# Gated S5, GLA and LRU branches with output projections and final norm

A Trainium2 kernel in Tile, and a series of changes to it. Each change is traced through the code, then its result is given.

The kernel normalises 784 token columns, projects them through `w_in`, runs the branches `branch_s5`, `branch_gla` and `branch_lru`, and spills their outputs to `yspill`. The operands of the large projections are split into `hi` and `lo` parts and TensorE adds three products in PSUM banks of the pools `psA` (`pm`, four slots) and `psB` (`br`, four slots). While the branches keep the vector engine busy, `tick` inserts `merge_tile` calls, which project one gate block and store its sigmoid in `gspill`; `strassen` makes most of the other gate blocks. The end loops multiply the branch projections by the gates, apply `w_o`, add the residual `z` and scale by the final norm. Tracked dependencies between tile accesses order the engines, and a tile that finds no free slot of its tag waits until the last access to an earlier tile of its tag is done.

## The inputs

The reference program's inputs, by name, type and shape:

~~~text
x_prompt: float32 [1, 512, 2048]
x_sample: float32 [1, 256, 2048]
meta_tokens: float32 [16, 2048]
norm_g: float32 [1, 2048]
w_in: float32 [1, 2048, 10784]
s5_lam_re: float32 [1, 2, 32, 64]
s5_lam_im: float32 [1, 2, 32, 64]
s5_log_step: float32 [1, 2, 32]
s5_b_re: float32 [1, 32, 64, 16]
s5_b_im: float32 [1, 32, 64, 16]
s5_c_re: float32 [1, 2, 32, 16, 64]
s5_c_im: float32 [1, 2, 32, 16, 64]
s5_d: float32 [1, 512]
s5_w_glu: float32 [1, 512, 512]
s5_b_glu: float32 [1, 512]
gla_w_gate_up: float32 [1, 2, 16, 256]
gla_b_gate: float32 [1, 2, 256]
gla_norm_g: float32 [1, 512]
conv_w: float32 [1, 4, 1024]
conv_b: float32 [1, 1024]
lru_w_a: float32 [1, 2, 8, 128, 128]
lru_b_a: float32 [1, 2, 1024]
lru_w_x: float32 [1, 2, 8, 128, 128]
lru_b_x: float32 [1, 2, 1024]
lru_lam: float32 [1, 2, 1024]
w_out_a: float32 [1, 512, 2048]
w_out_b: float32 [1, 512, 2048]
w_out_c: float32 [1, 1024, 2048]
w_o: float32 [1, 2048, 2048]
final_norm_g: float32 [2048]
~~~

## The kernel

This version passes the check below. Parts that the changes do not touch are left out, as marked.

~~~python
import math
import numpy as np
import concourse.bass as bass
from concourse import mybir
F32 = mybir.dt.float32
F32R = mybir.dt.float32r
I32 = mybir.dt.int32
AF = mybir.ActivationFunctionType
ALU = mybir.AluOpType
PSUM = bass.MemoryType.PSUM
DRAM = bass.MemoryType.DRAM
NM, NP_, NS = 16, 512, 256
T = NM + NP_ + NS
NT = NP_ + NS
KT = 16
EPS = 1e-6
HT = T // 2
HN = NT // 2
MAGIC = 12582912.0
BQ = None
FILLS = (9, 9, 9, 12, 20, 20, 14, 14)
SCRATCH = 1024
SPLITN = 12
NY = 8
VERBOSE = False
PRIO = 0
NST = 14
def rev(ap):
    l = [list(x) for x in ap.ap]
    st, n = l[-1]
    l[-1] = [-st, n]
    return bass.AP(ap.tensor, ap.offset + st * (n - 1), l)
class Paced:
    def __init__(self, eng):
        self.eng, self.us = eng, 0.0
    def __getattr__(self, name):
        f = getattr(self.eng, name)
        def call(*a, **k):
            out = k.get("out", a[0] if a else None)
            n = math.prod(out.shape[1:])
            fast = name in ("tensor_scalar", "tensor_copy", "memset")
            self.us += 0.065 + n * (0.00055 if fast else 0.00625 if name == "reciprocal" else 0.00104)
            return f(*a, **k)
        return call
def build(tc, A, out_p, out_s, dbg=None):
    nc = tc.nc
    V, S, PE, SP, G = Paced(nc.vector), nc.scalar, nc.tensor, nc.sync, nc.gpsimd
    dbg = dbg or {}
    def dump(name, ap):
        if name in dbg:
            S.dma_start(dbg[name], ap)
    cst = tc.alloc_tile_pool(name="cst", bufs=1)
    act = tc.alloc_tile_pool(name="act", bufs=1)
    wp = tc.alloc_tile_pool(name="wp", bufs=3)
    drm = tc.alloc_tile_pool(name="drm", bufs=1, space=DRAM)
    gspill = drm.tile([16, 128, 3, NT], F32, name="gspill")
    yspill = drm.tile([16, 128, NT], F32, name="yspill")
    xnorm = drm.tile([16, 128, NT], F32, name="xnorm")
    small = cst.tile([128, A["small"].shape[1]], F32, name="small")
    S.dma_start(small[:], A["small"])
    ones = cst.tile([128, 128], F32, name="ones")
    V.memset(ones[:], 1.0)
    cvals = cst.tile([128, 4], F32, name="cvals")
# ... lines 64 to 67 left out
    ident = cst.tile([128, 128], F32, name="ident")
    def col(name, i, n=1):
        o = SMALL[name][0] + i
        return small[:, o:o + n]
    def split(hi, lo, raw):
        S.activation(out=hi, in_=raw, func=AF.Copy)
        return V.tensor_tensor(out=lo, in0=raw, in1=hi.bitcast(F32), op=ALU.subtract)
    def load_w(src, shape=(128, 8, 128), eng=None, raws=None):
        raw = raws() if raws else wp.tile(list(shape), F32, name="raw", bufs=2)
        with tc.high_priority(offset=PRIO):
            (eng or SP).dma_start(raw[:], src)
        hi = wp.tile(list(shape), F32R, name="hi")
        lo = wp.tile(list(shape), F32R, name="lo")
        with tc.high_priority(offset=PRIO):
            split(hi[:], lo[:], raw[:])
        return hi, lo
    psA = tc.alloc_tile_pool(name="psA", bufs=4, space=PSUM)
    psB = tc.alloc_tile_pool(name="psB", bufs=4, space=PSUM)
    xh, xl = [], []
    gp = tc.alloc_tile_pool(name="gp", bufs=2)
    xin = tc.alloc_tile_pool(name="xin", bufs=8)
    acc = xin.tile([128, T], F32, name="acc", bufs=1)
    rstd = xin.tile([128, T], F32, name="rstd", bufs=1)
    def follow(ins, before):
        tc.add_manual_dep(ins.ins, before.ins.name, mybir.DependencyInfo(
            mybir.DependencyClass.NoSync, mybir.DependencyReason.DATA), reason="order")
    last = {}
    def load_x(k):
        xr = xin.tile([128, T], F32, name="xr")
        h = act.tile([128, T], F32R, name=f"h{k}")
        l = act.tile([128, T], F32R, name=f"l{k}")
# ... lines 99 to 108 left out
    def stat_x(k, xr):
        if k == 0:
            S.activation(out=acc[:], in_=xr[:], func=AF.Square)
        else:
            sq = xin.tile([128, T], F32, name="sq", bufs=2)
            S.activation(out=sq[:], in_=xr[:], func=AF.Square)
            V.tensor_tensor(out=acc[:], in0=acc[:], in1=sq[:], op=ALU.add)
    def rsqrt_newton(r, v, tmp):
        V.tensor_tensor(out=tmp, in0=r, in1=r, op=ALU.mult)
        V.tensor_tensor(out=tmp, in0=tmp, in1=v, op=ALU.mult)
        V.tensor_scalar(out=tmp, in0=tmp, scalar1=-0.5, scalar2=1.5, op0=ALU.mult, op1=ALU.add)
        V.tensor_tensor(out=r, in0=r, in1=tmp, op=ALU.mult)
    def make_rstd(bank):
        v = xin.tile([128, T], F32, name="v", bufs=1)
        tmp = xin.tile([128, T], F32, name="tmp", bufs=1)
        for h in range(2):
            sl = slice(h * HT, (h + 1) * HT)
            PE.matmul(bank[h][:, :HT], ones[:], acc[:, sl], start=True, stop=True)
            V.tensor_scalar(out=v[:, sl], in0=bank[h][:, :HT], scalar1=1.0 / 2048, scalar2=EPS,
                            op0=ALU.mult, op1=ALU.add)
            S.activation(out=tmp[:, sl], in_=v[:, sl], func=AF.Ln)
            S.activation(out=rstd[:, sl], in_=tmp[:, sl], func=AF.Exp, scale=-0.5)
            rsqrt_newton(rstd[:, sl], v[:, sl], tmp[:, sl])
    def proj_mm(ps, hi, lo, hk, n0, nw):
        for k in range(8):
            kt = hk * 8 + k
            for j, (w, xx) in enumerate(((hi, xh), (hi, xl), (lo, xh))):
                for h in range(2):
                    PE.matmul(ps[h][:, :nw], w[:, k, :], xx[kt][:, n0 + h * nw:n0 + (h + 1) * nw],
                              start=(kt == 0 and j == 0), stop=(kt == 15 and j == 2))
    def normalise(k):
        xr = xin.tile([128, T], F32, name="xr")
        SP.dma_start(xr[:], A["xT"][:, k, :])
        V.scalar_tensor_tensor(out=xr[:], in0=xr[:], scalar=col("norm_g", k), in1=rstd[:], op0=ALU.mult, op1=ALU.mult)
        split(xh[k][:], xl[k][:], xr[:])
        S.dma_start(xnorm[k], xr[:, NM:])
    def proj(ci, n0):
        nw = (T - n0) // 2
        ps = []
        for h in range(2):
            pm = psA.tile([128, 512], F32, name="pm")
            ps.append(pm)
        u = V.us
        for hk in range(2):
            hi, lo = load_w(A["w_in"][ci, :, hk * 8:(hk + 1) * 8, :])
            proj_mm(ps, hi, lo, hk, n0, nw)
        if ci < 36:
            credit(V.us - u)
        return ps
    def evac(dst, ps, n0, func=AF.Copy, scale=1.0):
        nw = (T - n0) // 2
        for h in range(2):
            S.activation(out=dst[:, h * nw:(h + 1) * nw], in_=ps[h][:, :nw], func=func, scale=scale)
    merges = list(enumerate(MERGES[:48 - 2 * NST]))
    fill = [0.0, FILLS[0]]
    def merge_tile():
        i, (d, b) = merges.pop(0)
        merge_out(proj(36 + i, NM), d, b)
    def merge_out(ps, d, b):
        g = gp.tile([128, NT], F32, name="g")
        evac(g[:], ps, NM, AF.Sigmoid)
        S.dma_start(gspill[d, :, b, :], g[:])
    def tick(us=0):
        while V.us - fill[0] >= fill[1] and merges:
            u = V.us
            merge_tile()
            fill[0] += fill[1] + V.us - u
    def credit(us):
        fill[0] = min(fill[0] + us + fill[1], V.us + fill[1])
    def bank(pool, name):
        t = pool.tile([128, 512], F32, name=name)
        return t
    turn = [0]
    def next_bank():
        turn[0] += 1
        return bank(psB, "br") if (turn[0] - 1) % 4 < 2 else bank(psA, "pm")
    ps0 = [bank(psA, "pm") for i in range(4)]
    gr = xin.tile([128, 16, 32], F32, name="gr", bufs=1)
    glr = xin.tile([128, T], F32, name="glr", bufs=1)
    gs = xin.tile([128, 16, 64], F32R, name="gs", bufs=1)
    xr = {0: load_x(0)}
    for hk in range(2):
        w01 = [[wp.tile([128, 8, 128], dt, name=nm, **kw) for dt, nm, kw in (
            (F32, "raw", {"bufs": 2}), (F32R, "hi", {}), (F32R, "lo", {}))] for i in range(2)]
        for c0, c1 in ((0, 1), (1, 8)) if hk == 0 else ((0, 8),):
            if c0:
                xr[1] = load_x(1)
            for i, (raw, hi, lo) in enumerate(w01):
                SP.dma_start(raw[:, c0:c1], A["w_in"][i, :, hk * 8 + c0:hk * 8 + c1, :])
                split(hi[:, c0:c1], lo[:, c0:c1], raw[:, c0:c1])
        for k in range(8):
            kt = hk * 8 + k
            stat_x(kt, xr[kt] if kt in xr else load_x(kt))
            for t, (raw, hi, lo) in enumerate(w01):
                for j, (w, xx) in enumerate(((hi, xh), (hi, xl), (lo, xh))):
                    for h in range(2):
                        PE.matmul(ps0[2 * t + h][:, :HT], w[:, k, :], xx[kt][:, h * HT:(h + 1) * HT],
# ... lines 206 to 221 left out
    ud = drm.tile([512, 8, T // 8], F32, name="ud")
    global BQ
    BQ = S
    def spill_u(n, ps):
        ut = xin.tile([128, 8, T // 8], F32, name="sq", bufs=2)
        uv = ut[:].rearrange("p i q -> p q i")
        for h in range(2):
            V.tensor_tensor(out=uv[:, h * HT // 8:(h + 1) * HT // 8, :],
                            in0=ps[h][:, :HT].rearrange("p (q i) -> p q i", i=8),
                            in1=rstd[:, h * HT:(h + 1) * HT].rearrange("p (q i) -> p q i", i=8), op=ALU.mult)
        SP.dma_start(ud[n * 128:(n + 1) * 128], ut[:])
    spill_u(0, ps0[:2])
    ps3 = proj(3, 0)
    spill_u(1, ps0[2:4])
    for h in range(2):
        sl = slice(h * HT, (h + 1) * HT)
        V.tensor_tensor(out=glr[:64, sl], in0=psg[h][:64, :HT], in1=rstd[:64, sl], op=ALU.mult)
    glrd = drm.tile([64, T], F32, name="glrd")
    S.dma_start(glrd[:], glr[:64, :])
    spill_u(2, ps0[4:])
    for k in range(SPLITN):
        normalise(k)
    ws = [load_w(A["w_in"][36, :, hk * 8:(hk + 1) * 8, :]) for hk in range(2)]
    for k in range(SPLITN, 16):
        normalise(k)
    pm = [bank(psA, "pm") for h in range(2)]
    for hk in range(2):
        proj_mm(pm, *ws[hk], hk, NM, HN)
    merge_out(pm, *merges.pop(0)[1])
    spill_u(3, ps3)
    merge_tile()
    xin.release()
    def pace(i):
        if VERBOSE:
            print("merges left", len(merges))
        fill[:] = [V.us if i in (0, 6, 7) else fill[0], FILLS[i]]
    E = dict(locals())
    branch_s5(E)
    pace(6)
    branch_gla(E)
    pace(7)
    branch_lru(E)
    pace(7)
    yh, yl = strassen(E)
    gp.release()
    mpool = tc.alloc_tile_pool(name="mpool", bufs=1, reuse_waits="tile")
    bp = tc.alloc_tile_pool(name="bp", bufs=2, reuse_waits="tile")
    for k in range(NY, 16):
        yr = bp.tile([128, NT], F32, name="yr", bufs=6)
        SP.dma_start(yr[:], yspill[k])
        h = act.tile([128, NT], F32R, name=f"h{k}")
        l = act.tile([128, NT], F32R, name=f"l{k}")
        split(h[:], l[:], yr[:])
        yh.append(h)
        yl.append(l)
    m = []
    for d in range(16):
        ws = [load_w(A["w_out"][d, :, hk * 8:(hk + 1) * 8, :]) for hk in range(2)]
        mt = mpool.tile([128, NT], F32, name=f"m{d}")
        for b, ks in enumerate((range(0, 4), range(4, 8), range(8, 16))):
            gt = bp.tile([128, NT], F32, name="gt", bufs=4)
            SP.dma_start(gt[:], gspill[d, :, b, :])
            ps = []
            for h in range(2):
                ps.append(next_bank())
            for k in ks:
                hi, lo = ws[k // 8]
                for j, (w, yy) in enumerate(((hi, yh), (hi, yl), (lo, yh))):
                    for h in range(2):
                        PE.matmul(ps[h][:, :HN], w[:, k % 8, :], yy[k][:, h * HN:(h + 1) * HN],
                                  start=(k == ks[0] and j == 0), stop=(k == ks[-1] and j == 2))
            for h in range(2):
                sl = slice(h * HN, (h + 1) * HN)
                if b == 0:
                    V.tensor_tensor(out=mt[:, sl], in0=ps[h][:, :HN], in1=gt[:, sl], op=ALU.mult)
                else:
                    V.tensor_tensor(out=gt[:, sl], in0=ps[h][:, :HN], in1=gt[:, sl], op=ALU.mult)
                    V.tensor_tensor(out=mt[:, sl], in0=mt[:, sl], in1=gt[:, sl], op=ALU.add)
        m.append(mt)
        dump(f"m{d}", mt[:])
    bp.release()
    mh, ml = [], []
    for k in range(16):
        h = act.tile([128, NT], F32R, name=f"h{k}")
        l = act.tile([128, NT], F32R, name=f"l{k}")
        split(h[:], l[:], m[k][:])
        mh.append(h)
        ml.append(l)
    def z_matmul(po, t, k, hi, lo, kk):
        ts = slice(t * 128, (t + 1) * 128)
        for j, (mm, w) in enumerate(((mh, hi), (mh, lo), (ml, hi))):
            PE.matmul(po[:], mm[k][:, ts], w[:, kk, :], start=(k == 0 and j == 0), stop=(k == 15 and j == 2))
    def z_add(po, t, cb):
        cs = slice(cb * 512, (cb + 1) * 512)
        V.tensor_tensor(out=z[t][:, cs], in0=po[:], in1=z[t][:, cs], op=ALU.add)
        junk = fp.tile([128, 512], F32, name="junk")
        S.activation(out=junk[:], in_=z[t][:, cs], func=AF.Square, accum_out=ssq[:, t, cb:cb + 1])
        if cb < 3:
            V.tensor_tensor(out=z[t][:, cs], in0=z[t][:, cs], in1=fg[:, cs], op=ALU.mult)
        if cb == 2:
            V.tensor_reduce(out=ssq[:, t, 4:5], in_=ssq[:, t, 0:3], axis=mybir.AxisListType.X, op=ALU.add)
            V.tensor_scalar(out=ssq[:, t, 4:5], in0=ssq[:, t, 4:5], scalar1=1.0 / 2048, scalar2=EPS,
                            op0=ALU.mult, op1=ALU.add)
    def load_wo(cb, k2, raws=None):
        return load_w(A["w_o"][cb, :, k2 * 2:(k2 + 1) * 2, :], (128, 2, 512), raws=raws)
    def raws():
        t = fp.tile([128, 2, 512], F32, name="lraw", bufs=4)
        return t
    def z_out(t):
        st = fp.tile([128, 4], F32, name="st", bufs=6)
        part = ssq[:, t, 4:5]
        S.activation(out=st[:, 1:2], in_=ssq[:, t, 3:4], func=AF.Sqrt, scale=1.0 / 2048, bias=part)
        V.scalar_tensor_tensor(out=st[:, 0:1], in0=ssq[:, t, 3:4], scalar=1.0 / 2048, in1=part,
                               op0=ALU.mult, op1=ALU.add)
        V.reciprocal(out=st[:, 2:3], in_=st[:, 1:2])
        rsqrt_newton(st[:, 2:3], st[:, 0:1], st[:, 3:4])
        dst = out_p[t * 128:(t + 1) * 128, :] if t < 4 else out_s[(t - 4) * 128:(t - 3) * 128, :]
        h1, h2, h3 = slice(0, 1024), slice(1024, 1536), slice(1536, 2048)
        V.scalar_tensor_tensor(out=z[t][:, h3], in0=z[t][:, h3], scalar=st[:, 2:3], in1=fg[:, h3],
                               op0=ALU.mult, op1=ALU.mult)
        S.activation(out=z[t][:, h1], in_=z[t][:, h1], func=AF.Copy, scale=st[:, 2:3])
        V.tensor_scalar(out=z[t][:, h2], in0=z[t][:, h2], scalar1=st[:, 2:3], scalar2=None, op0=ALU.mult)
        SP.dma_start(dst[:, h3], z[t][:, h3])
        SP.dma_start(dst[:, h2], z[t][:, h2])
        S.dma_start(dst[:, h1], z[t][:, h1])
    def z_block(cb):
        po = [next_bank() for t in range(6)]
        for k2 in range(8):
            hi, lo = load_wo(cb, k2)
            for kk in range(2):
                for t in range(6):
                    z_matmul(po[t], t, k2 * 2 + kk, hi, lo, kk)
        return po
    po = z_block(0)
    mpool.release()
    zp = tc.alloc_tile_pool(name="zp", bufs=1, reuse_waits="tile")
    fp = tc.alloc_tile_pool(name="fp", bufs=2, reuse_waits="tile")
    z = []
    for t in range(6):
        zt = zp.tile([128, 2048], F32, name=f"z{t}")
        SP.dma_start(zt[:], A["xtok"][t * 128:(t + 1) * 128, :])
        z.append(zt)
    fg = fp.tile([128, 2048], F32, name="fg", bufs=1)
    SP.dma_start(fg[:], A["final_g"].to_broadcast([128, 2048]))
    ssq = fp.tile([128, 6, 5], F32, name="ssq", bufs=1)
    for cb in range(3):
        for t in range(6):
            z_add(po[t], t, cb)
        if cb < 2:
            po = z_block(cb + 1)
    done = []
    for t0 in (0, 2, 4):
        po = [next_bank() for t in range(2)]
        ws = []
        for k2 in range(8):
            ws.append(load_wo(3, k2, raws))
            if t0 < 4 or k2 < 5:
                for kk in range(2):
                    for t in range(2):
                        z_matmul(po[t], t0 + t, k2 * 2 + kk, *ws[k2], kk)
            if k2 == 3 and done:
                for p, t in done:
                    z_add(p, t, 3)
                    z_out(t)
        if t0 == 4:
            for t in range(2):
                for k in range(10, 16):
                    z_matmul(po[t], t0 + t, k, *ws[k // 2], k % 2)
        done = [(po[t], t0 + t) for t in range(2)]
    for p, t in done:
        z_add(p, t, 3)
        z_out(t)
    fp.release()
    zp.release()
    psB.release()
    psA.release()
    drm.release()
    wp.release()
    act.release()
    cst.release()
def branch_s5(E):
    nc, tc, A = E["nc"], E["tc"], E["A"]
    V, S, PE, SP, G = E["V"], E["S"], E["PE"], E["SP"], E["G"]
    col, split, proj, tick, pace, psB, drm, dump, ident, ud = (E[k] for k in (
        "col", "split", "proj", "tick", "pace", "psB", "drm", "dump", "ident", "ud"))
    NG, L, NQ, NE = 32, 8, T // 8, 8
    WQ = 193
    TT = lambda o, x, y, op: V.tensor_tensor(out=o, in0=x, in1=y, op=op)
    STT = lambda o, x, s_, y, o0, o1: V.scalar_tensor_tensor(out=o, in0=x, scalar=s_, in1=y, op0=o0, op1=o1)
    TS = lambda o, x, s1, o0, s2=None, o1=None: V.tensor_scalar(
        out=o, in0=x, scalar1=s1, scalar2=s2, op0=o0, **({"op1": o1} if o1 is not None else {}))
    add, sub, mul = ALU.add, ALU.subtract, ALU.mult
    kd = drm.tile([NE, 128, 240], F32, name="kd")
    yd = drm.tile([512, L, 96], F32, name="yd")
    sp = tc.alloc_tile_pool(name="s5", bufs=1, reuse_waits="tile")
    U = sp.tile([128, NG, NQ], F32, name="U")
    W = sp.tile([128, NG, WQ], F32, name="W")
    Ap = sp.tile([128, 9, 2, 64], F32, name="Ap")
    CAr = sp.tile([128, 9, 64], F32, name="CAr")
    A8 = sp.tile([128, 2, 4, NG], F32, name="A8")
    Gt = sp.tile([128, 8, 2, 64], F32, name="Gt")
    bt = sp.tile([128, NE, 2, 4, 16], F32, name="bt")
    SP.dma_start(bt[:], A["s5_b"])
    pp = tc.alloc_tile_pool(name="s5p", bufs=1, reuse_waits="tile")
    pace(0)
    prm = pp.tile([128, 3, 64], F32, name="prm")
    E["follow"](SP.dma_start(prm[:], A["s5_p"]), E["last"]["load"])
    udv = ud[:].rearrange("(g c) i q -> i c g q", c=16)
    for i in range(L):
        SP.dma_start(U[i * 16:(i + 1) * 16], udv[L - 1 - i])
    lr, li, ls = prm[:, 0, :], prm[:, 1, :], prm[:, 2, :]
    tt = [pp.tile([128, 64], F32, name=f"tt{i}")[:] for i in range(10)]
    dt, th, mag, n1, r, z, sn, cs, b1, b2 = tt
    def rnd(o, x):
        TS(o, x, MAGIC, add)
        TS(o, o, MAGIC, sub)
# ... lines 438 to 450 left out
    STT(sn, sn, 1.0, r, add, mul)
    TS(cs, z, 2.443315711809948e-5, mul)
    STT(cs, cs, -1.388731625493765e-3, z, add, mul)
    STT(cs, cs, 4.166664568298827e-2, z, add, mul)
    STT(cs, cs, -0.5, z, add, mul)
    TS(cs, cs, 1.0, add)
# ... lines 457 to 491 left out
    def cmul(o, x, y, k):
        t1 = pp.tile([128, 8, 64], F32, name="ct1")
        t2 = pp.tile([128, 8, 64], F32, name="ct2")
        TT(t1[:, :k], x[0], y[0], mul)
        TT(t2[:, :k], x[1], y[1], mul)
        TT(o[0], t1[:, :k], t2[:, :k], sub)
        TT(t1[:, :k], x[0], y[1], mul)
        TT(t2[:, :k], x[1], y[0], mul)
        TT(o[1], t1[:, :k], t2[:, :k], add)
# ... lines 501 to 520 left out
    def coef(tab, base, kstep, k0, nk):
        ap = tab
        return bass.AP(ap.tensor, ap.offset + base, [list(ap.ap[0]), [1, 4], [kstep, nk], [0, 16]])
    bb = tc.alloc_tile_pool(name="s5x", bufs=2, reuse_waits="tile")
    def chunk_basis(e, d):
        bv = [bt[:, e, i].unsqueeze(2).to_broadcast([128, 4, 8, 16]) for i in range(2)]
        ba = bb.tile([128, 4, 8, 16], F32, name="ba")
        tb = bb.tile([128, 4, 8, 16], F32, name="tb", bufs=1)
# ... lines 529 to 533 left out
        ps = psB.tile([128, 512], F32, name="br")
        for g in range(4):
            PE.transpose(ps[:, g * 128:(g + 1) * 128], ba[:, g].rearrange("p i c -> p (i c)"), ident[:])
        et = bb.tile([128, 4, 128], F32, name="et")
        S.copy(out=et[:], in_=ps[:].rearrange("p (g n) -> p g n", g=4))
        return e, d, et
    def chunk_in(e, d, et):
        ps = psB.tile([128, 512], F32, name="br")
        for g in range(4):
            PE.matmul(ps[:, g * NQ:(g + 1) * NQ], et[:, g, :], U[:, e * 4 + g, :], start=True, stop=True)
        gs, pv = slice(e * 4, (e + 1) * 4), ps[:, :4 * NQ].rearrange("p (g q) -> p g q", g=4)
        if d == 0:
            S.copy(out=W[:, gs, 97:193], in_=pv[:, :, 1:97])
            S.copy(out=W[:, gs, 0:1], in_=pv[:, :, 0:1])
        else:
            S.copy(out=W[:, gs, 2:97], in_=rev(pv[:, :, 3:98]))
    pace(1)
    basis = chunk_basis(0, 0)
    for i in range(1, 2 * NE):
        nxt = chunk_basis(i // 2, i % 2)
        chunk_in(*basis)
        basis = nxt
        tick(2.5)
    chunk_in(*basis)
    bb.release()
    swap = [(i + 16) % 32 for i in range(32)]
    def advance(src, dst, r, n):
        w0 = W[:, 0, 0:1]
        prev, cur = (bass.AP(w0.tensor, w0.offset + q, [list(w0.ap[0]), [64, n], [WQ, NG]]) for q in (src, dst))
        pr = [sp.tile([128, 3, NG], F32, name=f"sc{i}", bufs=1)[:, :n] for i in range(2)]
        V.stream_shuffle(out=pr[0], in_=prev, mask=swap)
        TT(pr[1], prev, A8[:, 0, r:r + n, :], mul)
        TT(pr[0], pr[0], A8[:, 1, r:r + n, :], mul)
        TT(cur, cur, pr[1], add)
        TT(cur, cur, pr[0], add)
    pace(2)
    V.memset(W[:, :, 1:2], 0.0)
    V.memset(W[:, :, 33:34], 0.0)
    advance(0, 97, 2, 1)
    V.tensor_copy(out=W[:, :, 161:162], in_=W[:, :, 97:98])
    for q in range(63):
        if q < 31:
            advance(33 + q, 34 + q, 1, 3)
        elif q == 31:
            advance(33 + q, 34 + q, 1, 2)
        else:
            advance(q - 31, q - 30, 0, 3)
        tick()
    bb = tc.alloc_tile_pool(name="s5y", bufs=2, reuse_waits="tile")
    def within(e):
        ct = bb.tile([128, 2, 2, 4, 16], F32, name="ct")
        BQ.dma_start(ct[:], A["s5_c"][:, e])
        ca, kb = [], []
        for d in range(2):
            c = bb.tile([128, 4, 9, 16], F32, name=f"ca{d}", bufs=3)
            tb = bb.tile([128, 4, 9, 16], F32, name="tc", bufs=1)
            cv = [ct[:, i, d].unsqueeze(2).to_broadcast([128, 4, 9, 16]) for i in range(2)]
            o = d * 32 + e * 4
            s1, s2 = (64, 128) if d == 0 else (-64, -128)
            o1, o2 = (0, 0) if d == 0 else (8 * 64, 8 * 128)
            TT(c[:], coef(CAr[:], o + o1, s1, 0, 9), cv[0], mul)
            TT(tb[:], coef(Ap[:], o + o2 + 64, s2, 0, 9), cv[1], mul)
            TT(c[:], c[:], tb[:], sub)
            ca.append(c)
            b0 = bb.tile([128, 5, 16], F32, name=f"b0{d}", bufs=1)
            b1_ = bb.tile([128, 4, 16], F32, name="b1")
            g0 = Gt[:, 0, 0, o:o + 4].unsqueeze(2).to_broadcast([128, 4, 16])
            g1 = Gt[:, 0, 1, o:o + 4].unsqueeze(2).to_broadcast([128, 4, 16])
            V.memset(b0[:, 4, :], 0.0)
            TT(b0[:, :4], bt[:, e, 0], g0, mul)
            TT(b1_[:], bt[:, e, 1], g1, mul)
            TT(b0[:, :4], b0[:, :4], b1_[:], add)
            kb.append(b0)
        ps = psB.tile([128, 512], F32, name="br")
        for g in range(4):
            rows = slice(32 * g, 32 * g + 32)
            for d in range(2):
                PE.matmul(ps[rows, d * 128:(d + 1) * 128], kb[d][:, g:g + 2, :],
                          ca[d][:, g, d:d + 8, :], start=True, stop=True)
        kt = bb.tile([128, 240], F32, name="kt")
        S.copy(out=kt[:, 0:128], in_=ps[:, 128:256])
        S.copy(out=kt[:, 128:240], in_=ps[:, 16:128])
        TT(kt[:, 112:128], kt[:, 112:128], ps[:, 0:16], add)
        S.dma_start(kd[e], kt[:])
        tp = bb.tile([128, 4, 128], F32, name="tp", bufs=3)
        for g in range(4):
            k0 = kd[e, 32 * g:32 * g + 1, 0:1]
            BQ.dma_start(tp[:, g, :], bass.AP(k0.tensor, k0.offset, [[16, 8], [240, 16], [1, 128]]))
        return ca, tp
    def chunk_out(e, ca, tp):
        ps = psB.tile([128, 512], F32, name="br")
        for g in range(4):
            gg = e * 4 + g
            reg = ps[:, g * 96:(g + 1) * 96]
            PE.matmul(reg, tp[:, g, :], U[:, gg, 2:NQ], start=True, stop=False)
            PE.matmul(reg, ca[1][:, g, 0:8, :], rev(W[:, gg, 1:97]), start=False, stop=False)
            PE.matmul(reg, ca[0][:, g, 1:9, :], W[:, gg, 97:193], start=False, stop=True)
        S.copy(out=W[:, e * 4:(e + 1) * 4, 97:193], in_=ps[:, :384].rearrange("p (g q) -> p g q", g=4))
        if e % 4 == 3:
            gs = slice((e - 3) * 4, (e + 1) * 4)
            ydv = yd[:].rearrange("(g c) j q -> j c g q", c=16)
            for j in range(L):
                BQ.dma_start(ydv[j, :, gs], W[j * 16:(j + 1) * 16, gs, 97:193])
        tick(8)
    pace(3)
    prep = [within(0), within(1)]
    for e in range(NE):
        if e + 2 < NE:
            prep.append(within(e + 2))
        chunk_out(e, *prep.pop(0))
    bb.release()
    sp.release()
    fp = tc.alloc_tile_pool(name="s5f", bufs=2, reuse_waits="tile")
    pace(4)
    zz, zh, zl = [], [], []
    for n in range(4):
        rows = slice(n * 128, (n + 1) * 128)
        ut = fp.tile([128, L, 96], F32, name="fu")
        BQ.dma_start(ut[:], ud[rows, :, 2:NQ])
        y = fp.tile([128, NT], F32, name="fy")
# ... lines 654 to 656 left out
        t = fp.tile([128, NT], F32, name="ft")
        S.activation(out=t[:], in_=y[:], func=AF.Square)
        TS(t[:], t[:], 0.044715, mul, 1.0, add)
        TT(t[:], t[:], y[:], mul)
        S.activation(out=t[:], in_=t[:], func=AF.Tanh, scale=math.sqrt(2.0 / math.pi))
        z = fp.tile([128, NT], F32, name=f"fz{n}", bufs=1)
        STT(z[:], t[:], 1.0, y[:], add, mul)
        h = fp.tile([128, NT], F32R, name=f"fh{n}", bufs=1)
        l = fp.tile([128, NT], F32R, name=f"fl{n}", bufs=1)
# ... lines 666 to 672 left out
    for m in range(4):
        raw = fp.tile([128, 4, 128], F32, name="fw")
        SP.dma_start(raw[:], A["w_glu"][m])
        whi = fp.tile([128, 4, 128], F32R, name="fwh")
        wlo = fp.tile([128, 4, 128], F32R, name="fwl")
        split(whi[:], wlo[:], raw[:])
        sg_ = fp.tile([128, NT], F32, name="ft")
        for h in range(2):
            sl = slice(h * HN, (h + 1) * HN)
            ps = psB.tile([128, 512], F32, name="br")
# ... lines 683 to 689 left out
        yo = fp.tile([128, NT], F32, name="fy")
        s2 = fp.tile([128, NT], F32, name="fu")
# ... lines 692 to 701 left out
def branch_gla(E):
    nc, tc, A = E["nc"], E["tc"], E["A"]
    V, S, PE, SP, G = E["V"], E["S"], E["PE"], E["SP"], E["G"]
    col, split, proj, evac, tick, psB = (E[k] for k in ("col", "split", "proj", "evac", "tick", "psB"))
    ones, ident = E["ones"], E["ident"]
    NTL = 6
    IG = 1.0 / 16
    lp = tc.alloc_tile_pool(name="gla", bufs=1, reuse_waits="tile")
    glr = lp.tile([128, T], F32, name="glr")
    V.memset(glr[64:, :], 0.0)
    SP.dma_start(glr[:64, :], E["glrd"][:])
    masks = lp.tile([128, 2, 128], I32, name="masks")
    SP.dma_start(masks[:], A["gla_mask"])
    def tmp():
        return lp.tile([128, T], F32, name="tmp", bufs=4)
    qsp, qip, am = [], [], []
    for i in range(2):
        t = lp.tile([128, 2, 2, 128], F32, name=f"qsp{i}")
        V.memset(t[:], 0.0)
        qsp.append(t)
        t = lp.tile([128, 2, 2, 128], F32, name=f"qip{i}")
        V.memset(t[:], 0.0)
        qip.append(t)
        t = lp.tile([128, 2, 2, 128], F32, name=f"am{i}")
# ... lines 726 to 728 left out
    for hp in range(2):
        kk = lp.tile([128, T], F32, name="kk")
        evac(kk[:], proj(10 + hp, 0), 0)
        qq = lp.tile([128, NT], F32, name="qq")
        evac(qq[:], proj(8 + hp, NM), NM, scale=0.125)
        wup = lp.tile([128, 2, 128], F32, name="wup")
        SP.dma_start(wup[:], A["gla_up"][:, :, hp * 128:(hp + 1) * 128])
        bc = lp.tile([128, 2, T], F32, name="bc")
        for d in range(2):
            ab = tmp()
            zm = tmp()
            for h in range(2):
                sl = slice(h * HT, (h + 1) * HT)
                ps = psB.tile([128, 512], F32, name="br")
# ... lines 743 to 760 left out
        vt = lp.tile([128, 7, 2, 128], F32, name="vt")
# ... lines 762 to 765 left out
        for h in range(2):
            for g0, blks in ((0, (0, 1, 2, 3)), (4, (4, 5, 6))):
                ps = psB.tile([128, 512], F32, name="br")
# ... lines 769 to 779 left out
        st = lp.tile([128, 2, NTL, 128], F32, name="st")
        dec = lp.tile([128, 2, NTL], F32, name="dec")
        S.activation(out=dec[:, 0, :], in_=bc[:, 0, 143:T:128], func=AF.Exp, scale=IG)
        S.activation(out=dec[:, 1, :], in_=bc[:, 1, 16:T:128], func=AF.Exp, scale=IG)
        for d in range(2):
# ... lines 785 to 794 left out
            kt = lp.tile([128, 5, 128], F32, name="kt", bufs=2)
            need = (0, 1, 2, 3, 5) if d == 0 else (2, 3, 4, 6)
            ps = psB.tile([128, 512], F32, name="br")
# ... lines 798 to 801 left out
            if d == 0:
                ps = psB.tile([128, 512], F32, name="br")
                PE.transpose(ps[:16, 0:128], kd[:, 0:16], ident[:])
                S.copy(out=kt[:16, 4, :], in_=ps[:16, 0:128])
                ps = psB.tile([128, 512], F32, name="br")
# ... lines 807 to 812 left out
            for b in order:
                ps = psB.tile([128, 512], F32, name="br")
# ... lines 815 to 828 left out
        oo = lp.tile([128, 2, NT], F32, name="oo")
        for t in range(NTL):
# ... lines 831 to 836 left out
            dm = lp.tile([128, 2, 128], F32, name="dm", bufs=2)
            ek = lp.tile([128, 2, 128], F32, name="ek", bufs=2)
            ei = lp.tile([128, 2, 128], F32, name="ei", bufs=2)
# ... lines 840 to 850 left out
            pa = psB.tile([128, 512], F32, name="br")
# ... lines 852 to 856 left out
            at = lp.tile([128, 2, 128], F32, name="at", bufs=2)
            V.tensor_tensor(out=at[:], in0=a[:, 0, :, :], in1=a[:, 1, :, :], op=ALU.add)
            po = psB.tile([128, 512], F32, name="br")
# ... lines 860 to 867 left out
        for h in range(2):
# ... lines 869 to 874 left out
            for i in range(2):
                sl = slice(i * HN, (i + 1) * HN)
                ps = psB.tile([128, 512], F32, name="br")
# ... lines 878 to 888 left out
def exp_acc(V, out, x, pool, n, tag):
    r = pool.tile([128, n], F32, name=tag + "r")
    k = pool.tile([128, n], F32, name=tag + "k")
    ki = pool.tile([128, n], I32, name=tag + "i")
# ... lines 893 to 903 left out
def branch_lru(E):
    nc, tc, A = E["nc"], E["tc"], E["A"]
    V, S, PE, SP, G = E["V"], E["S"], E["PE"], E["SP"], E["G"]
    col, split, proj, evac, tick, psB = (E[k] for k in ("col", "split", "proj", "evac", "tick", "psB"))
    XW, CW, HC = 808, 804, 402
    lp = tc.alloc_tile_pool(name="lp", bufs=1, reuse_waits="tile")
    lam = col("lru_lam", 0, 16)
    cp = lp.tile([128, 16], F32, name="cp")
    cn = lp.tile([128, 16], F32, name="cn")
    t0 = lp.tile([128, 16], F32, name="t0")
    t1 = lp.tile([128, 16], F32, name="t1")
    t2 = lp.tile([128, 16], F32, name="t2")
# ... lines 916 to 931 left out
    for i in range(2):
        xp = lp.tile([128, XW], F32, name=f"xp{i}")
# ... lines 934 to 937 left out
    def finish(n, hb):
        finish_branch(E, lambda: lp.tile([128, NT], F32, name="gtmp", bufs=2), proj(28 + n, NM), hb[:], 8 + n)
    for n in range(8):
# ... lines 941 to 946 left out
        gw = lp.tile([128, 512], F32, name="gw")
        SP.dma_start(gw[:], A["lru_w"][n])
        gwh = lp.tile([128, 512], F32R, name="gwh")
        gwl = lp.tile([128, 512], F32R, name="gwl")
        split(gwh[:], gwl[:], gw[:])
        xc = lp.tile([128, CW], F32, name="xc")
# ... lines 953 to 957 left out
        xch = lp.tile([128, CW], F32R, name="xch")
        xcl = lp.tile([128, CW], F32R, name="xcl")
# ... lines 960 to 964 left out
        for gi in range(4):
            gt = lp.tile([128, CW], F32, name=f"gt{gi}")
            for h in range(2):
                sl = slice(h * HC, (h + 1) * HC)
                ps = psB.tile([128, 512], F32, name="br")
# ... lines 970 to 975 left out
        for d in range(2):
            r, gi = gate[2 * d], gate[2 * d + 1]
            ci = d * 8 + n
            a = lp.tile([128, CW], F32, name=f"a{d}")
            S.activation(out=a[:], in_=r[:], func=AF.Exp, scale=cn[:, ci:ci + 1])
            S.activation(out=r[:], in_=r[:], func=AF.Tanh, scale=cp[:, ci:ci + 1])
            q = lp.tile([128, CW], F32, name="q")
# ... lines 983 to 987 left out
            if d == 0:
                hf = lp.tile([128, CW], F32, name="hf")
# ... lines 990 to 992 left out
            else:
                hb = lp.tile([128, NT], F32, name="hb")
# ... lines 995 to 1003 left out
def finish_branch(E, tmp, ps, h, k):
    V, S = E["V"], E["S"]
    gv = tmp()[:, :NT]
    sg = tmp()[:, :NT]
    for i in range(2):
        sl = slice(i * HN, (i + 1) * HN)
        V.tensor_tensor(out=gv[:, sl], in0=ps[i][:, :HN], in1=h[:, sl], op=ALU.mult)
    E["evac"](sg, ps, NM, AF.Sigmoid)
    V.tensor_tensor(out=gv, in0=gv, in1=sg, op=ALU.mult)
    S.dma_start(E["yspill"][k], gv)
    E["dump"](f"y{k}", gv)
def strassen(E):
    nc, tc, A = E["nc"], E["tc"], E["A"]
    V, S, PE, SP = E["V"], E["S"], E["PE"], E["SP"]
# ... lines 1018 to 1021 left out
    sp = tc.alloc_tile_pool(name="st", bufs=1, reuse_waits="tile")
    sh, sl = [[None] * 8 for i in range(3)], [[None] * 8 for i in range(3)]
    for k in range(8):
        for i in range(3):
            sh[i][k] = sp.tile([128, HN], F32R, name=f"sh{i}{k}")
            sl[i][k] = sp.tile([128, HN], F32R, name=f"sl{i}{k}")
    xp = tc.alloc_tile_pool(name="stx", bufs=1, reuse_waits="tile")
    def load(k, o, n, **kw):
        x = xp.tile([128, n], F32, **kw)
        SP.dma_start(x[:], xnorm[k, :, o:o + n])
        return x[:]
    def sums(k):
        xa = load(k, 0, NT, name="xa", bufs=2)
        s_, x, u = load(k + 8, HN, HN, name="x", bufs=2), xa[:, :HN], xa[:, HN:]
        V.tensor_tensor(out=s_, in0=s_, in1=u, op=add)
        split(sh[0][k][:], sl[0][k][:], s_)
        V.tensor_tensor(out=s_, in0=s_, in1=x, op=sub)
        split(sh[1][k][:], sl[1][k][:], s_)
        V.tensor_tensor(out=u, in0=u, in1=x, op=sub)
        split(sh[2][k][:], sl[2][k][:], u)
    def last_sum(k):
        x = load(k + 8, 0, HN, name="x", bufs=2)
        s_ = xp.tile([128, HN], F32, name="y", bufs=2)[:]
        V.tensor_tensor(out=s_, in0=sh[1][k][:].bitcast(F32), in1=sl[1][k][:].bitcast(F32), op=add)
        V.tensor_tensor(out=s_, in0=x, in1=s_, op=sub)
        split(xh[k][:, t2], xl[k][:, t2], s_)
# ... lines 1048 to 1055 left out
    tp = tc.alloc_tile_pool(name="stt", bufs=1, reuse_waits="tile")
    xp = tc.alloc_tile_pool(name="sty", bufs=2, reuse_waits="tile")
    def weights(i, sb):
        r = wp.tile([128, 4, 2, 128], F32, name="raw", bufs=2)
        SP.dma_start(r[:], A["w_st"][i, sb])
        rh = wp.tile([128, 3, 2, 128], F32R, name="hi")
        rl = wp.tile([128, 3, 2, 128], F32R, name="lo")
        split(rh[:], rl[:], r[:, 1:4])
        t = tp.tile([128, 4, 2, 128], F32, name="t")
# ... lines 1065 to 1067 left out
        th = wp.tile([128, 4, 2, 128], F32R, name="hi")
        tl = wp.tile([128, 4, 2, 128], F32R, name="lo")
# ... lines 1070 to 1075 left out
    xp = tc.alloc_tile_pool(name="stu", bufs=1, reuse_waits="tile")
    for i in range(NST):
# ... lines 1078 to 1091 left out
        u2 = xp.tile([128, HN], F32, name="u2")
        u3 = xp.tile([128, HN], F32, name="u3")
        g1 = gp.tile([128, NT], F32, name="g")
        g2 = gp.tile([128, NT], F32, name="g")
        lo, hi = slice(0, HN), slice(HN, NT)
        P = {j: p[:, :HN] for j, p in ps.items()}
# ... lines 1098 to 1110 left out
    for k in range(NY):
        h = E["act"].tile([128, NT], F32R, name=f"h{k}")
        l = E["act"].tile([128, NT], F32R, name=f"l{k}")
        for o in (0, HN):
            yr = sp.tile([128, HN], F32, name=free.pop(0))
# ... lines 1116 to 1123 left out
MERGES = [(d + e, b) for d in range(0, 16, 2) for b in range(3) for e in range(2)]
SMALL = {}
def layout(inp):
    f = lambda n: np.asarray(inp[n])
    D = {}
# ... lines 1129 to 1149 left out
    def add(name, a):
        SMALL[name] = (sum(c.shape[1] for c in cols), a.shape[1])
        cols.append(np.ascontiguousarray(a, dtype=a.dtype))
# ... lines 1153 to 1158 left out
    def rows(re, im):
        st = np.stack([re.reshape(4, 16, *re.shape[1:]), im.reshape(4, 16, *im.shape[1:])], axis=1)
        return st.reshape(128, *re.shape[1:])
# ... lines 1162 to 1194 left out
_OUTS = [((1, NP_, 2048), "float32"), ((1, NS, 2048), "float32")]
def kernel(**inputs):
# ... lines 1197 to 1199 left out
    D = layout(inputs)
    nc = _bacc.Bacc("TRN2", target_bir_lowering=False, num_devices=1, dynamic_dma_scratch_size=SCRATCH)
    arrays, A = {}, {}
    for name, a in D.items():
        a = np.ascontiguousarray(a)
        arrays[f"in_{name}"] = a
        A[name] = nc.dram_tensor(f"in_{name}", a.shape, mybir.dt.from_np(a.dtype), kind="ExternalInput").ap()
    outs = [nc.dram_tensor(f"out_{i}", s, mybir.dt.from_np(np.dtype(d)), kind="ExternalOutput").ap()
# ... lines 1208 to 1213 left out
~~~

## The check

Each version is built for the chip and then run in the instruction-level simulator with its race detector on. The run must end, and the outputs must be finite and agree with the reference within bounds. A version can fail by a data race (a PSUM bank conflict among them), a semaphore race, a deadlock, NaN or inf, wrong values, a read of memory that it has not written, or a refusal by the build. The simulator fills memory that was never written with NaN and refuses most reads of bytes that still belong to an earlier tile. Tile gives a tile its slot at its first write; tiles of one tag take their slots in the order in which the code first writes them, while other ready work may be reordered; a deadlock over slots is found when the kernel is built.

## Change 1, to the kernel above

~~~diff
--- before.py
+++ after.py
@@ -566,19 +566,6 @@
         TT(pr[0], pr[0], A8[:, 1, r:r + n, :], mul)
         TT(cur, cur, pr[1], add)
         TT(cur, cur, pr[0], add)
-    pace(2)
-    V.memset(W[:, :, 1:2], 0.0)
-    V.memset(W[:, :, 33:34], 0.0)
-    advance(0, 97, 2, 1)
-    V.tensor_copy(out=W[:, :, 161:162], in_=W[:, :, 97:98])
-    for q in range(63):
-        if q < 31:
-            advance(33 + q, 34 + q, 1, 3)
-        elif q == 31:
-            advance(33 + q, 34 + q, 1, 2)
-        else:
-            advance(q - 31, q - 30, 0, 3)
-        tick()
     bb = tc.alloc_tile_pool(name="s5y", bufs=2, reuse_waits="tile")
     def within(e):
         ct = bb.tile([128, 2, 2, 4, 16], F32, name="ct")
~~~

The change deletes the `pace(2)` phase of `branch_s5`: the two memsets of `W`, the copy into column 161, and every call of `advance` with its `tick()`. Two things are to be checked: whether every column of `W` that `chunk_out` reads is written and holds the state it needs, and whether the remaining `tick` calls and later code still get every `gspill` block written before it is read.

`chunk_in` fills `W` in two parts. For d = 0 it copies into `W[:, gs, 97:193]` and `W[:, gs, 0:1]`; for d = 1 it copies 95 columns into `W[:, gs, 2:97]`. Together these are column 0 and columns 2 to 192. Column 1 has one printed writer, `V.memset(W[:, :, 1:2], 0.0)`, and it is in the deleted block.

`chunk_out` for e = 0 issues `PE.matmul(reg, ca[1][:, g, 0:8, :], rev(W[:, gg, 1:97]), start=False, stop=False)`, which streams columns 96 down to 1. The pool `s5` opens after `xin.release()`, so `W` can lie on space that tiles of `xin` had before, and nothing has written column 1 for `W`. The simulator refuses this matmul's read of such bytes. The written columns also lack the carry that `advance` adds; that second fault would show only in the outputs, after this read.

The `gspill` blocks are read by `SP.dma_start(gt[:], gspill[d, :, b, :])`, after `strassen(E)`. The matmul in `branch_s5` stands earlier and decides.

Verdict: it reads memory that it has not written, or goes out of bounds.

Result: the version read memory that it had not written, or went out of bounds.

~~~text
RuntimeError: Attempt to read data for sbuf tensor W_1126 (id: 139) accessed memory that's potentially conflicting with
  - gs_98 (line 188, 
~~~

## Change 2, to the kernel above

~~~diff
--- before.py
+++ after.py
@@ -425,7 +425,7 @@
     pp = tc.alloc_tile_pool(name="s5p", bufs=1, reuse_waits="tile")
     pace(0)
     prm = pp.tile([128, 3, 64], F32, name="prm")
-    E["follow"](SP.dma_start(prm[:], A["s5_p"]), E["last"]["load"])
+    SP.dma_start(prm[:], A["s5_p"])
     udv = ud[:].rearrange("(g c) i q -> i c g q", c=16)
     for i in range(L):
         SP.dma_start(U[i * 16:(i + 1) * 16], udv[L - 1 - i])
@@ -585,7 +585,7 @@
         BQ.dma_start(ct[:], A["s5_c"][:, e])
         ca, kb = [], []
         for d in range(2):
-            c = bb.tile([128, 4, 9, 16], F32, name=f"ca{d}", bufs=3)
+            c = bb.tile([128, 4, 9, 16], F32, name=f"ca{d}")
             tb = bb.tile([128, 4, 9, 16], F32, name="tc", bufs=1)
             cv = [ct[:, i, d].unsqueeze(2).to_broadcast([128, 4, 9, 16]) for i in range(2)]
             o = d * 32 + e * 4
@@ -615,7 +615,7 @@
         S.copy(out=kt[:, 128:240], in_=ps[:, 16:128])
         TT(kt[:, 112:128], kt[:, 112:128], ps[:, 0:16], add)
         S.dma_start(kd[e], kt[:])
-        tp = bb.tile([128, 4, 128], F32, name="tp", bufs=3)
+        tp = bb.tile([128, 4, 128], F32, name="tp")
         for g in range(4):
             k0 = kd[e, 32 * g:32 * g + 1, 0:1]
             BQ.dma_start(tp[:, g, :], bass.AP(k0.tensor, k0.offset, [[16, 8], [240, 16], [1, 128]]))
@@ -629,8 +629,8 @@
             PE.matmul(reg, ca[1][:, g, 0:8, :], rev(W[:, gg, 1:97]), start=False, stop=False)
             PE.matmul(reg, ca[0][:, g, 1:9, :], W[:, gg, 97:193], start=False, stop=True)
         S.copy(out=W[:, e * 4:(e + 1) * 4, 97:193], in_=ps[:, :384].rearrange("p (g q) -> p g q", g=4))
-        if e % 4 == 3:
-            gs = slice((e - 3) * 4, (e + 1) * 4)
+        if e % 2 == 1:
+            gs = slice((e - 1) * 4, (e + 1) * 4)
             ydv = yd[:].rearrange("(g c) j q -> j c g q", c=16)
             for j in range(L):
                 BQ.dma_start(ydv[j, :, gs], W[j * 16:(j + 1) * 16, gs, 97:193])
~~~

The change drops the ordering edge on the `prm` load, cuts `ca0`, `ca1` and `tp` from three buffers to two, and stores `yd` after every second `e`. Two things are to be checked: whether the `yd` stores cover each group once after its `W` columns are final, and whether `within(e + 2)` can get its slots given what `prep` holds and the order of `br` tiles.

The store runs at e = 1, 3, 5 and 7 with groups 0:8, 8:16, 16:24 and 24:32, so each of the 32 groups is stored once. The `S.copy` into `W[:, e * 4:(e + 1) * 4, 97:193]` for both values of e precedes it in the code, and the tracked dependency orders the two. The dropped `prm` edge was a `NoSync` one that set an order for the load, and the tracked dependencies on `prm` remain.

At e = 0, `prep` holds the results of `within(0)` and `within(1)`, so both `ca0` slots are taken. Their last readers are matmuls of `chunk_out(0)` and `chunk_out(1)`. `within(2)` comes first in the code, and its `TT(c[:], coef(CAr[:], o + o1, s1, 0, 9), cv[0], mul)` needs a third slot, so it waits for `chunk_out(0)`.

The `ps` of `chunk_out(0)` has tag `br`, whose tiles are first written in code order, so the `ps` of `within(2)` must be written before it. That write is a matmul reading `ca[d][:, g, d:d + 8, :]`, the tile that still has no slot. Each side waits for the other, and the circle is closed.

Verdict: it deadlocks.

Result: the version deadlocked.

~~~text
DeadlockException: Deadlock detected!
Tile ct_3618 (needed by I-3619, InstDMACopy from kernel.py::585) is waiting for a slot of tag 'ct' (without tag= or offset=, a tile's tag is its name) of pool 's5y' (bufs=2); all of that tag's slots are held by ct_3382, ct_3553.
Tile ca0_3384 (needed by I-3386, InstTensorTensor from kernel.py::43) is waiting for a slot of tag 'ca0' (without tag= or offset=, a tile's tag is its name) of pool 's5y' (bufs=2); all of that tag's slots are held by ca0_3298, ca0_3341.
Tile ca1_3395 (needed by I-3397, InstTensorTensor from kernel.py::43) is waiting for a slot of tag 'ca1' (without tag= or offset=, a tile's tag is its name) of pool 's5y' (bufs=2); all of that tag's slots are held by ca1_3309, ca1_3352.
[cut]
~~~

## Change 3, to the kernel above

This one passes the check and is taken as given; a later change starts from it.

~~~diff
--- before.py
+++ after.py
@@ -18,13 +18,14 @@
 HN = NT // 2
 MAGIC = 12582912.0
 BQ = None
-FILLS = (9, 9, 9, 12, 20, 20, 14, 14)
+FILLS = (0.2, 0.7, 1.7, 0.6, 1, 0, 0, 0)
 SCRATCH = 1024
+AHEAD = 6
 SPLITN = 12
 NY = 8
 VERBOSE = False
 PRIO = 0
-NST = 14
+NST = 16
 def rev(ap):
     l = [list(x) for x in ap.ap]
     st, n = l[-1]
@@ -148,19 +149,15 @@
         for h in range(2):
             pm = psA.tile([128, 512], F32, name="pm")
             ps.append(pm)
-        u = V.us
         for hk in range(2):
             hi, lo = load_w(A["w_in"][ci, :, hk * 8:(hk + 1) * 8, :])
             proj_mm(ps, hi, lo, hk, n0, nw)
-        if ci < 36:
-            credit(V.us - u)
         return ps
     def evac(dst, ps, n0, func=AF.Copy, scale=1.0):
         nw = (T - n0) // 2
         for h in range(2):
             S.activation(out=dst[:, h * nw:(h + 1) * nw], in_=ps[h][:, :nw], func=func, scale=scale)
     merges = list(enumerate(MERGES[:48 - 2 * NST]))
-    fill = [0.0, FILLS[0]]
     def merge_tile():
         i, (d, b) = merges.pop(0)
         merge_out(proj(36 + i, NM), d, b)
@@ -168,13 +165,45 @@
         g = gp.tile([128, NT], F32, name="g")
         evac(g[:], ps, NM, AF.Sigmoid)
         S.dma_start(gspill[d, :, b, :], g[:])
+    fill = dict(rate=0.0, us=0.0, k=16, ws=[], last=False)
+    def fill_weights():
+        i, hk = divmod(fill["next"], 2)
+        fill["next"] += 1
+        fill["ws"].append(load_w(A["w_in"][36 + i, :, hk * 8:(hk + 1) * 8, :]))
+    def fill_step():
+        if fill["k"] == 16:
+            i, (d, b) = merges.pop(0)
+            ps = []
+            for h in range(2):
+                pm = psA.tile([128, 512], F32, name="pm")
+                ps.append(pm)
+            fill.update(k=0, d=d, b=b, ps=ps)
+            if not fill["ws"]:
+                fill["next"] = 2 * i
+                fill_weights()
+        k, ps = fill["k"], fill["ps"]
+        if k % 8 == AHEAD and (k < 8 or merges) and not (k > 8 and fill["last"]):
+            fill_weights()
+        hi, lo = fill["ws"][0]
+        for j, (w, xx) in enumerate(((hi, xh), (hi, xl), (lo, xh))):
+            for h in range(2):
+                PE.matmul(ps[h][:, :HN], w[:, k % 8, :], xx[k][:, NM + h * HN:NM + (h + 1) * HN],
+                          start=(k == 0 and j == 0), stop=(k == 15 and j == 2))
+        fill["k"] = k + 1
+        if k % 8 == 7:
+            fill["ws"].pop(0)
+        if k == 15:
+            merge_out(ps, fill["d"], fill["b"])
     def tick(us=0):
-        while V.us - fill[0] >= fill[1] and merges:
+        while V.us > fill["us"] and merges and fill["rate"]:
             u = V.us
-            merge_tile()
-            fill[0] += fill[1] + V.us - u
-    def credit(us):
-        fill[0] = min(fill[0] + us + fill[1], V.us + fill[1])
+            fill_step()
+            fill["us"] += 1 / fill["rate"] + V.us - u
+    def flush():
+        fill["last"] = True
+        while fill["k"] < 16 or fill["ws"]:
+            fill_step()
+        fill["last"] = False
     def bank(pool, name):
         t = pool.tile([128, 512], F32, name=name)
         return t
@@ -254,7 +283,9 @@
     def pace(i):
         if VERBOSE:
             print("merges left", len(merges))
-        fill[:] = [V.us if i in (0, 6, 7) else fill[0], FILLS[i]]
+        if i > 4:
+            flush()
+        fill.update(rate=FILLS[i], us=V.us)
     E = dict(locals())
     branch_s5(E)
     pace(6)
@@ -566,19 +597,6 @@
         TT(pr[0], pr[0], A8[:, 1, r:r + n, :], mul)
         TT(cur, cur, pr[1], add)
         TT(cur, cur, pr[0], add)
-    pace(2)
-    V.memset(W[:, :, 1:2], 0.0)
-    V.memset(W[:, :, 33:34], 0.0)
-    advance(0, 97, 2, 1)
-    V.tensor_copy(out=W[:, :, 161:162], in_=W[:, :, 97:98])
-    for q in range(63):
-        if q < 31:
-            advance(33 + q, 34 + q, 1, 3)
-        elif q == 31:
-            advance(33 + q, 34 + q, 1, 2)
-        else:
-            advance(q - 31, q - 30, 0, 3)
-        tick()
     bb = tc.alloc_tile_pool(name="s5y", bufs=2, reuse_waits="tile")
     def within(e):
         ct = bb.tile([128, 2, 2, 4, 16], F32, name="ct")
@@ -604,6 +622,7 @@
             TT(b1_[:], bt[:, e, 1], g1, mul)
             TT(b0[:, :4], b0[:, :4], b1_[:], add)
             kb.append(b0)
+            tick()
         ps = psB.tile([128, 512], F32, name="br")
         for g in range(4):
             rows = slice(32 * g, 32 * g + 32)
@@ -635,8 +654,21 @@
             for j in range(L):
                 BQ.dma_start(ydv[j, :, gs], W[j * 16:(j + 1) * 16, gs, 97:193])
         tick(8)
+    prep = [within(0), within(1)]
+    pace(2)
+    V.memset(W[:, :, 1:2], 0.0)
+    V.memset(W[:, :, 33:34], 0.0)
+    advance(0, 97, 2, 1)
+    V.tensor_copy(out=W[:, :, 161:162], in_=W[:, :, 97:98])
+    for q in range(63):
+        if q < 31:
+            advance(33 + q, 34 + q, 1, 3)
+        elif q == 31:
+            advance(33 + q, 34 + q, 1, 2)
+        else:
+            advance(q - 31, q - 30, 0, 3)
+        tick()
     pace(3)
-    prep = [within(0), within(1)]
     for e in range(NE):
         if e + 2 < NE:
             prep.append(within(e + 2))
~~~

## Change 4, to the kernel above

~~~diff
--- before.py
+++ after.py
@@ -316,12 +316,7 @@
         V.tensor_tensor(out=z[t][:, cs], in0=po[:], in1=z[t][:, cs], op=ALU.add)
         junk = fp.tile([128, 512], F32, name="junk")
         S.activation(out=junk[:], in_=z[t][:, cs], func=AF.Square, accum_out=ssq[:, t, cb:cb + 1])
-        if cb < 3:
-            V.tensor_tensor(out=z[t][:, cs], in0=z[t][:, cs], in1=fg[:, cs], op=ALU.mult)
-        if cb == 2:
-            V.tensor_reduce(out=ssq[:, t, 4:5], in_=ssq[:, t, 0:3], axis=mybir.AxisListType.X, op=ALU.add)
-            V.tensor_scalar(out=ssq[:, t, 4:5], in0=ssq[:, t, 4:5], scalar1=1.0 / 2048, scalar2=EPS,
-                            op0=ALU.mult, op1=ALU.add)
+        V.tensor_tensor(out=z[t][:, cs], in0=z[t][:, cs], in1=fg[:, cs], op=ALU.mult)
     def load_wo(cb, k2, raws=None):
         return load_w(A["w_o"][cb, :, k2 * 2:(k2 + 1) * 2, :], (128, 2, 512), raws=raws)
     def raws():
@@ -329,21 +324,17 @@
         return t
     def z_out(t):
         st = fp.tile([128, 4], F32, name="st", bufs=6)
-        part = ssq[:, t, 4:5]
-        S.activation(out=st[:, 1:2], in_=ssq[:, t, 3:4], func=AF.Sqrt, scale=1.0 / 2048, bias=part)
-        V.scalar_tensor_tensor(out=st[:, 0:1], in0=ssq[:, t, 3:4], scalar=1.0 / 2048, in1=part,
-                               op0=ALU.mult, op1=ALU.add)
+        V.tensor_reduce(out=st[:, 0:1], in_=ssq[:, t, :], axis=mybir.AxisListType.X, op=ALU.add)
+        V.tensor_scalar(out=st[:, 0:1], in0=st[:, 0:1], scalar1=1.0 / 2048, scalar2=EPS, op0=ALU.mult, op1=ALU.add)
+        S.activation(out=st[:, 1:2], in_=st[:, 0:1], func=AF.Sqrt)
         V.reciprocal(out=st[:, 2:3], in_=st[:, 1:2])
         rsqrt_newton(st[:, 2:3], st[:, 0:1], st[:, 3:4])
         dst = out_p[t * 128:(t + 1) * 128, :] if t < 4 else out_s[(t - 4) * 128:(t - 3) * 128, :]
-        h1, h2, h3 = slice(0, 1024), slice(1024, 1536), slice(1536, 2048)
-        V.scalar_tensor_tensor(out=z[t][:, h3], in0=z[t][:, h3], scalar=st[:, 2:3], in1=fg[:, h3],
-                               op0=ALU.mult, op1=ALU.mult)
+        h1, h2 = slice(0, 1024), slice(1024, 2048)
         S.activation(out=z[t][:, h1], in_=z[t][:, h1], func=AF.Copy, scale=st[:, 2:3])
         V.tensor_scalar(out=z[t][:, h2], in0=z[t][:, h2], scalar1=st[:, 2:3], scalar2=None, op0=ALU.mult)
-        SP.dma_start(dst[:, h3], z[t][:, h3])
+        S.dma_start(dst[:, h1], z[t][:, h1])
         SP.dma_start(dst[:, h2], z[t][:, h2])
-        S.dma_start(dst[:, h1], z[t][:, h1])
     def z_block(cb):
         po = [next_bank() for t in range(6)]
         for k2 in range(8):
@@ -363,7 +354,7 @@
         z.append(zt)
     fg = fp.tile([128, 2048], F32, name="fg", bufs=1)
     SP.dma_start(fg[:], A["final_g"].to_broadcast([128, 2048]))
-    ssq = fp.tile([128, 6, 5], F32, name="ssq", bufs=1)
+    ssq = fp.tile([128, 6, 4], F32, name="ssq", bufs=1)
     for cb in range(3):
         for t in range(6):
             z_add(po[t], t, cb)
@@ -375,7 +366,7 @@
         ws = []
         for k2 in range(8):
             ws.append(load_wo(3, k2, raws))
-            if t0 < 4 or k2 < 5:
+            if t0 < 4 or k2 < 6:
                 for kk in range(2):
                     for t in range(2):
                         z_matmul(po[t], t0 + t, k2 * 2 + kk, *ws[k2], kk)
@@ -385,7 +376,7 @@
                     z_out(t)
         if t0 == 4:
             for t in range(2):
-                for k in range(10, 16):
+                for k in range(12, 16):
                     z_matmul(po[t], t0 + t, k, *ws[k // 2], k % 2)
         done = [(po[t], t0 + t) for t in range(2)]
     for p, t in done:
~~~

The change applies `fg` to all four column blocks in `z_add`, computes the whole norm in `z_out` from a four-column `ssq`, and defers only k 12 to 15 in the last pass. Two things are to be checked: whether each `Square` reads `z[t]` before the `fg` multiply and fills `ssq` before its reduce, and whether each k enters `po` once with live `ws` tiles.

In `z_add` the residual add writes `z[t][:, cs]`, `Square` reads it, and the multiply by `fg[:, cs]` then overwrites the same 512 columns. The tracked write-after-read dependency holds the multiply until `Square` has read. The Trainium skill, on its page "ScalarE activation tables", states that the accumulator output adds the results along the free dimension, so each call fills one column of `ssq[:, t, cb:cb + 1]`. The loop over `cb` fills columns 0 to 2, and `z_add(p, t, 3)` fills column 3 just before `z_out(t)`, whose `tensor_reduce` thus reads four written columns. `h1` and `h2` scale and store 1024 + 1024 columns, all already multiplied by `fg`.

In the last pass `k2 < 6` issues k = 0 to 11 and `range(12, 16)` issues the other four, so each of 16 values enters `po` once, with `start` at k = 0 and `stop` at k = 15. The late matmuls read `ws[6]` and `ws[7]`. Two `hi` and two `lo` tiles are live there, each tag has three slots, and no weight load follows.

Verdict: it passes the check.

Result: the version passed the check.

## Change 5, to the kernel above

~~~diff
--- before.py
+++ after.py
@@ -152,8 +152,6 @@
         for hk in range(2):
             hi, lo = load_w(A["w_in"][ci, :, hk * 8:(hk + 1) * 8, :])
             proj_mm(ps, hi, lo, hk, n0, nw)
-        if ci < 36:
-            credit(V.us - u)
         return ps
     def evac(dst, ps, n0, func=AF.Copy, scale=1.0):
         nw = (T - n0) // 2
~~~

The change removes the `credit` call from `proj`, so the vector time spent on splitting branch weights now counts towards the next merge in `tick`. Two things are to be checked: whether `merge_tile` at its new positions can always get `pm`, `raw`, `hi`, `lo` and `g` slots without a cycle of waits, and whether every entry of `merges` still reaches `gspill` once before it is read.

`merge_tile` takes two of four `pm` slots and, through `load_w`, one `raw`, `hi` and `lo` per half. `proj` calls no `tick`, so no `wp` tile of a branch's `proj` is still to be read by later code when a merge starts. The merge's own splits, matmuls, `evac` and store give back `raw`, `hi`, `lo`, `pm` and `g`. The printed branch callers, such as `evac(kk[:], proj(10 + hp, 0), 0)` and `finish_branch`, read both banks with no `tick` between. First writes follow code order, so each slot wait points to earlier code and no circle forms.

`credit` set `fill[0]` to the smaller of `fill[0] + us + fill[1]` and `V.us + fill[1]`. `fill[0]` stays at or below `V.us + fill[1]`, since neither `tick` nor `credit` sets it higher, `V.us` only grows, and of the printed `pace` calls only `pace(6)` lowers the interval, and it resets `fill[0]`; so a credit only postponed merges. The kernel above passes, so its `merges` are emptied despite that delay; here `V.us - fill[0]` reaches `fill[1]` no later, and a merge's own vector time is still added back. `merges.pop(0)` takes each distinct pair once, and the loop stops on an empty list.

Verdict: it passes the check.

Result: the version passed the check.

## Change 6, on top of change 3

~~~diff
--- before.py
+++ after.py
@@ -622,7 +622,6 @@
             TT(b1_[:], bt[:, e, 1], g1, mul)
             TT(b0[:, :4], b0[:, :4], b1_[:], add)
             kb.append(b0)
-            tick()
         ps = psB.tile([128, 512], F32, name="br")
         for g in range(4):
             rows = slice(32 * g, 32 * g + 32)
@@ -654,21 +653,8 @@
             for j in range(L):
                 BQ.dma_start(ydv[j, :, gs], W[j * 16:(j + 1) * 16, gs, 97:193])
         tick(8)
+    pace(3)
     prep = [within(0), within(1)]
-    pace(2)
-    V.memset(W[:, :, 1:2], 0.0)
-    V.memset(W[:, :, 33:34], 0.0)
-    advance(0, 97, 2, 1)
-    V.tensor_copy(out=W[:, :, 161:162], in_=W[:, :, 97:98])
-    for q in range(63):
-        if q < 31:
-            advance(33 + q, 34 + q, 1, 3)
-        elif q == 31:
-            advance(33 + q, 34 + q, 1, 2)
-        else:
-            advance(q - 31, q - 30, 0, 3)
-        tick()
-    pace(3)
     for e in range(NE):
         if e + 2 < NE:
             prep.append(within(e + 2))
~~~

The change removes the `tick()` inside `within` and the `pace(2)` block with its memsets and `advance` loop, and puts `pace(3)` before `prep` is filled. Two things are to be checked: whether the remaining ticks and later code complete every entry of `merges` before `gspill` is read, and whether every `W` column read by `chunk_out` has been written and carries the scanned state.

In the version it starts from, `MERGES[:48 - 2 * NST]` with `NST = 16` lists 16 blocks. Two are popped before `E` is built; of the other 14, each that `fill_step` pops takes 16 calls of it. `tick` issues steps only while the rate is above 0, which ends with `FILLS[4]`, and `flush` finishes only a block already begun or prefetched. The diff removes 63 ticks of the scan and 16 of `within`. The `gspill` blocks are read at `SP.dma_start(gt[:], gspill[d, :, b, :])`, after `strassen(E)`.

`branch_s5` comes before that. `chunk_in` writes columns 97 to 192 and 0 for d = 0, and columns 2 to 96 for d = 1. The printed writer of column 1 is `V.memset(W[:, :, 1:2], 0.0)`, now gone.

The first `chunk_out` streams `rev(W[:, gg, 1:97])` into `PE.matmul`, 96 columns ending at column 1. Nothing has written column 1 for `W`, which can lie in space that `xin.release()` gave back, and the simulator refuses most reads of bytes that still belong to an earlier tile, this matmul's included. The missing carry of `advance` is a second fault, visible only in later values.

Verdict: it reads memory that it has not written, or goes out of bounds.

Result: the version read memory that it had not written, or went out of bounds.

~~~text
RuntimeError: Attempt to read data for sbuf tensor W_1126 (id: 139) accessed memory that's potentially conflicting with
  - gs_98 (line 217, 
~~~
